# A change to a kernel

A Trainium2 kernel in Tile. Each change is traced through the code before it is run; then its result is given, and at the end why.

## The reference

~~~python
import jax, jax.numpy as jnp
from jax import lax
import numpy as np
D_MODEL = 1024
BATCH = 1
SEQ = 2048
DEPTH = 1
CHUNK = 64
Q_BLOCK = 2 * CHUNK
CONV_WIDTH = 31
D_CONV = D_MODEL // 2
SB_HEADS = 8
SB_HEAD_DIM = 64
D_SB = SB_HEADS * SB_HEAD_DIM
EPS = 1e-6
IN_SIZES = (2 * D_CONV, D_CONV, D_SB, D_SB, D_SB, D_SB, D_MODEL, D_MODEL)
D_IN = sum(IN_SIZES)
IN_SPLITS = tuple(int(i) for i in np.cumsum(IN_SIZES)[:-1])
kernel_name = "hybrid_conformer_conv_stickbreaking_gated"
def rms_norm(x, g):
    xf = x.astype(jnp.float32)
    y = xf * lax.rsqrt(jnp.mean(xf * xf, axis=-1, keepdims=True) + EPS)
    return (y * g.astype(jnp.float32)).astype(x.dtype)
def layer_norm(x, g, b):
    xf = x.astype(jnp.float32)
    mu = jnp.mean(xf, axis=-1, keepdims=True)
    xc = xf - mu
    var = jnp.mean(xc * xc, axis=-1, keepdims=True)
    y = xc * lax.rsqrt(var + EPS) * g.astype(jnp.float32) + b.astype(jnp.float32)
    return y.astype(x.dtype)
def conformer_conv_branch(glu_in, gate, w_dw, b_dw, ln_g, ln_b, w_proj):
    a, b = jnp.split(glu_in, 2, axis=-1)
    u = a * jax.nn.sigmoid(b)
    u = lax.conv_general_dilated(
        u, w_dw[:, None, :].astype(u.dtype), window_strides=(1,),
        padding=[(CONV_WIDTH - 1, 0)],
        dimension_numbers=("NWC", "WIO", "NWC"),
        feature_group_count=D_CONV) + b_dw
    u = layer_norm(u, ln_g, ln_b)
    u = jax.nn.silu(u) * jax.nn.silu(gate)
    return u @ w_proj
def stick_breaking_attention(q, k, v):
    scale = SB_HEAD_DIM ** -0.5
    seq = q.shape[1]
    outs = []
    for start in range(0, seq, Q_BLOCK):
        end = start + Q_BLOCK
        qb = q[:, start:end]
        kb = k[:, :end]
        vb = v[:, :end]
        z = jnp.einsum("bqhd,bkhd->bhqk", qb, kb,
                       preferred_element_type=jnp.float32) * scale
        t_idx = start + jnp.arange(Q_BLOCK)[:, None]
        s_idx = jnp.arange(end)[None, :]
        mask = s_idx < t_idx
        log_beta = jax.nn.log_sigmoid(z)
        log_1m_beta = jnp.where(mask, log_beta - z, 0.0)
        suffix = lax.cumsum(log_1m_beta, axis=3, reverse=True) - log_1m_beta
        weights = jnp.where(mask, jnp.exp(log_beta + suffix), 0.0)
        outs.append(jnp.einsum("bhqk,bkhd->bqhd", weights.astype(v.dtype), vb))
    return jnp.concatenate(outs, axis=1)
def head_rms_norm(x, g):
    xf = x.astype(jnp.float32)
    y = xf * lax.rsqrt(jnp.mean(xf * xf, axis=-1, keepdims=True) + EPS)
    return (y * g.astype(jnp.float32)).astype(x.dtype)
def setup_inputs(seed: int = 0) -> dict:
    key = jax.random.key(seed)
    ks = jax.random.split(key, 16)
    f32 = jnp.float32
    x = jax.random.normal(ks[0], (BATCH, SEQ, D_MODEL), f32)
    c = jax.random.normal(ks[1], (BATCH, D_MODEL), f32)
    w_ada = jax.random.normal(ks[2], (DEPTH, D_MODEL, 3 * D_MODEL), f32) * (0.1 * D_MODEL ** -0.5)
    b_small = 0.02 * jax.random.normal(ks[3], (DEPTH, 3 * D_MODEL), f32)
    b_ada = b_small + jnp.concatenate(
        [jnp.zeros((DEPTH, 2 * D_MODEL), f32), jnp.ones((DEPTH, D_MODEL), f32)], axis=-1)
    norm_g = 1.0 + 0.02 * jax.random.normal(ks[4], (DEPTH, D_MODEL), f32)
    w_in = jax.random.normal(ks[5], (DEPTH, D_MODEL, D_IN), f32) * D_MODEL ** -0.5
    q_gain = 1.0 + 0.02 * jax.random.normal(ks[6], (DEPTH, SB_HEAD_DIM), f32)
    k_gain = 1.0 + 0.02 * jax.random.normal(ks[7], (DEPTH, SB_HEAD_DIM), f32)
    w_dw = jax.random.normal(ks[8], (DEPTH, CONV_WIDTH, D_CONV), f32) * CONV_WIDTH ** -0.5
    b_dw = 0.02 * jax.random.normal(ks[9], (DEPTH, D_CONV), f32)
    ln_g = 1.0 + 0.02 * jax.random.normal(ks[10], (DEPTH, D_CONV), f32)
    ln_b = 0.02 * jax.random.normal(ks[11], (DEPTH, D_CONV), f32)
    w_conv_out = jax.random.normal(ks[12], (DEPTH, D_CONV, D_MODEL), f32) * D_CONV ** -0.5
    w_sb_out = jax.random.normal(ks[13], (DEPTH, D_SB, D_MODEL), f32) * D_SB ** -0.5
    w_out = jax.random.normal(ks[14], (DEPTH, D_MODEL, D_MODEL), f32) * D_MODEL ** -0.5
    return {"x": x, "c": c, "w_ada": w_ada, "b_ada": b_ada, "norm_g": norm_g, "w_in": w_in,
            "q_gain": q_gain, "k_gain": k_gain, "w_dw": w_dw, "b_dw": b_dw, "ln_g": ln_g,
            "ln_b": ln_b, "w_conv_out": w_conv_out, "w_sb_out": w_sb_out, "w_out": w_out}
def reference(x, c, w_ada, b_ada, norm_g, w_in, q_gain, k_gain, w_dw, b_dw, ln_g, ln_b,
              w_conv_out, w_sb_out, w_out):
    bsz, seq, _ = x.shape
    c_act = jax.nn.silu(c)
    for l in range(DEPTH):
        mod = c_act @ w_ada[l] + b_ada[l]
        shift, scale, gate = jnp.split(mod[:, None, :], 3, axis=-1)
        h = rms_norm(x, norm_g[l]) * (1.0 + scale) + shift
        u = h @ w_in[l]
        glu_in, gate_a, q, k, v, gate_b, m_a, m_b = jnp.split(u, IN_SPLITS, axis=-1)
        y_a = conformer_conv_branch(glu_in, gate_a, w_dw[l], b_dw[l], ln_g[l], ln_b[l], w_conv_out[l])
        q = head_rms_norm(q.reshape(bsz, seq, SB_HEADS, SB_HEAD_DIM), q_gain[l])
        k = head_rms_norm(k.reshape(bsz, seq, SB_HEADS, SB_HEAD_DIM), k_gain[l])
        v = v.reshape(bsz, seq, SB_HEADS, SB_HEAD_DIM)
        o = stick_breaking_attention(q, k, v).reshape(bsz, seq, D_SB)
        y_b = (o * jax.nn.silu(gate_b)) @ w_sb_out[l]
        y = jax.nn.sigmoid(m_a) * y_a + jax.nn.sigmoid(m_b) * y_b
        x = x + gate * (y @ w_out[l])
    return x
_drawn_inputs = setup_inputs
def setup_inputs(seed=0):
    import zlib
    import numpy as np
    out = dict(_drawn_inputs(seed))
    spreads = {}
    factors = {'norm_g': 6.537, 'q_gain': 8.0, 'k_gain': 8.0, 'b_dw': 7.866, 'ln_g': 8.0, 'ln_b': 8.0}
    for name, (base, spread) in spreads.items():
        noise = np.random.default_rng([zlib.crc32(name.encode()), seed]).standard_normal(out[name].shape)
        drawn = base * np.exp(spread * noise) if base else spread * noise
        out[name] = __import__('jax').numpy.asarray(drawn.astype(out[name].dtype))
    for name, factor in factors.items():
        out[name] = (out[name] * factor).astype(out[name].dtype)
    return out
~~~

## The kernel

This version passes the check below. Parts that the changes do not touch are left out, as marked.

~~~python
from contextlib import ExitStack
import concourse.bass as bass
import concourse.tile as tile
from concourse import mybir
from concourse.masks import make_identity
from concourse._compat import with_exitstack
F32 = mybir.dt.float32
F32R = mybir.dt.float32r
BF16 = mybir.dt.bfloat16
I32 = mybir.dt.int32
AF = mybir.ActivationFunctionType
ALU = mybir.AluOpType
AX = mybir.AxisListType
PSUM = bass.MemoryType.PSUM
DRAM = bass.MemoryType.DRAM
P = 128
SEQ = 2048
D = 1024
KC = D // P
CH = 512
NCH = SEQ // CH
NTB = SEQ // P
DC = 512
JC = DC // P
CW = 31
NH = 8
HD = 64
EPS = 1e-6
MAGIC = 0x5F3759DF
NXT = 8
NWA = 3
RATE = 4
NP = 3
LATE = 600
B_GLU_A, B_GLU_B, B_GA = 0, 4, 8
B_GB, B_MA, B_MB = 24, 28, 36
def f(ap):
    return ap.bitcast(F32)
@with_exitstack
def trunk_kernel(
# ... lines 41 to 48 left out
    w_in: bass.AP,
    w_qkv: bass.AP,
    q_gain: bass.AP,
    k_gain: bass.AP,
# ... lines 53 to 55 left out
    ln_b: bass.AP,
    w_cs: bass.AP,
    w_out: bass.AP,
    out_t: bass.AP,
):
    nc = tc.nc
    cp = ctx.enter_context(tc.tile_pool(name="cp", bufs=1))
    dp = ctx.enter_context(tc.tile_pool(name="dp", bufs=1, space=DRAM))
    def dram(name, shape, dt):
        return dp.tile(shape, dt, name=name, tag=name)
    def rsqrt(pool, v, n, tag, pool_eng=False):
        y = pool.tile([P, n], F32, tag=tag + "y", name=tag + "y")
        t = pool.tile([P, n], F32, tag=tag + "t", name=tag + "t")
        (nc.gpsimd if pool_eng else nc.vector).tensor_scalar(
            out=y.bitcast(I32), in0=v.bitcast(I32), scalar1=-0.5, scalar2=MAGIC,
            op0=ALU.mult, op1=ALU.add)
        for _ in range(3):
            if pool_eng:
                nc.gpsimd.tensor_tensor(out=t, in0=y, in1=y, op=ALU.mult)
                nc.gpsimd.tensor_tensor(out=t, in0=t, in1=v, op=ALU.mult)
                nc.gpsimd.tensor_scalar(out=t, in0=t, scalar1=-0.5, scalar2=1.5,
                                        op0=ALU.mult, op1=ALU.add)
                nc.gpsimd.tensor_tensor(out=y, in0=t, in1=y, op=ALU.mult)
            else:
                nc.vector.scalar_tensor_tensor(out=t, in0=y, scalar=-0.5, in1=y,
                                               op0=ALU.mult, op1=ALU.mult)
# ... lines 82 to 85 left out
    def split_into(src, hi, lo, lo_eng=None):
        for o in range(0, 1024, CH):
            s = slice(o, o + CH)
            wl = wpa.tile([P, CH], F32, tag="wl", name="wl", bufs=2)
            nc.sync.dma_start(wl, src[:, s])
            nc.scalar.copy(out=hi[:, s], in_=wl)
            (lo_eng or nc.gpsimd).tensor_tensor(out=lo[:, s], in0=wl, in1=f(hi[:, s]),
                                                op=ALU.subtract)
    def load_piece(pool, src):
        hi = pool.tile([P, 1024], F32R, tag="whi", name="whi")
        lo = pool.tile([P, 1024], F32R, tag="wlo", name="wlo")
        split_into(src, hi, lo)
        return hi, lo
    pin = [False]
    def mm(*a, **k):
        i = nc.tensor.matmul(*a, **k)
        if pin[0]:
            tc.keep_in_program_order(i)
    def tr(*a):
        i = nc.tensor.transpose(*a)
        if pin[0]:
            tc.keep_in_program_order(i)
    def mm3(ps, whi, wlo, rhi, rlo, start, stop):
        mm(ps, whi, rhi, start=start, stop=False)
        mm(ps, whi, rlo, start=False, stop=False)
        mm(ps, wlo, rhi, start=False, stop=stop)
    def dense(ps, w, rhs, nk, k0=0):
        whi, wlo = w
        rhi, rlo = rhs
        for kc in range(nk):
            s = slice((k0 + kc) * P, (k0 + kc + 1) * P)
            mm3(ps, whi[:, s], wlo[:, s], rhi[kc], rlo[kc], kc == 0, kc == nk - 1)
    ident = cp.tile([P, P], F32, name="ident")
    make_identity(nc, ident)
    invc = cp.tile([P, 1], F32, name="invc")
    nc.gpsimd.memset(invc, 1.0 / DC)
    kst_d = [[dram(f"kst{h}_{g}", [P, CH], F32) for g in range(NCH)] for h in range(NH)]
    qst_d = [[dram(f"qst{h}_{g}", [P, CH], F32) for g in range(NCH)] for h in range(NH)]
# ... lines 124 to 131 left out
    wpa = ctx.enter_context(tc.tile_pool(name="wpa", bufs=2))
    hst = ExitStack()
    hp = hst.enter_context(tc.tile_pool(name="hp", bufs=1))
    hT_ = {}
    def h_tiles(pool, g):
        hT_[g] = tuple([pool.tile([P, CH], F32R, name=f"h{p}{kc}_{g}") for kc in range(KC)]
                       for p in ("hi", "lo"))
    def hT(g):
        return hT_[g]
    ORDER = list(reversed(range(NCH)))
    for g in ORDER[:3]:
        h_tiles(hp, g)
    with ExitStack() as s1:
        sm = s1.enter_context(tc.tile_pool(name="sm1", reuse_waits="tile", bufs=2,
                                           side="right"))
        def load_const(ap, n, name):
            t = sm.tile([P, n], F32, name=name, bufs=1)
            nc.sync.dma_start(t, ap)
            return t
        npiece = [0]
        def piece(src):
            npiece[0] += 1
            return load_piece(wpb if npiece[0] % 3 == 0 else wpa, src)
        def nat_mm(ps, w2, b, half, i, kc, start, stop):
            rh, rl = hT(b)
            t = slice((2 * half + i) * P, (2 * half + i + 1) * P)
            w = slice((kc % 4) * 256, (kc % 4 + 1) * 256)
            wh, wl = w2[kc // 4][0][:, w], w2[kc // 4][1][:, w]
            mm(ps[:, i, :], rh[kc][:, t], wh, start=start, stop=False)
            mm(ps[:, i, :], rh[kc][:, t], wl, start=False, stop=False)
            mm(ps[:, i, :], rl[kc][:, t], wh, start=False, stop=stop)
        def nat_tile(pd, w2, b, half):
            ps = pd.tile([P, 2, 256], F32, tag="pd", name="pd")
            for i in range(2):
                for kc in range(KC):
                    nat_mm(ps, w2, b, half, i, kc, kc == 0, kc == KC - 1)
            return ps
        sq_ = ExitStack()
        qp = sq_.enter_context(tc.tile_pool(name="qp", reuse_waits="tile", bufs=1, side="right"))
        pd = sq_.enter_context(tc.tile_pool(name="pd1", reuse_waits="tile", bufs=5, space=PSUM))
        pt = sq_.enter_context(tc.tile_pool(name="pt1", reuse_waits="tile", bufs=3, space=PSUM))
        mod = sm.tile([P, 24], F32, name="mod", bufs=1)
        gate = cp.tile([P, KC], F32, name="gate")
        def mod_col(j, ca, wa):
            nc.sync.dma_start(wa, w_ada[j])
            nc.vector.scalar_tensor_tensor(out=wa, in0=wa, scalar=1.0, in1=ca,
                                           op0=ALU.mult, op1=ALU.mult,
                                           accum_out=mod[:, j:j + 1])
        todo = []
        deferred = []
        def tick():
            for d in deferred:
                d[0] -= 1
            while deferred and deferred[0][0] <= 0:
                deferred.pop(0)[1]()
            pump(RATE)
        def pump(n):
            with tc.high_priority(offset=-LATE):
                for _ in range(min(n, len(todo))):
                    todo.pop(0)()
        def qk_group(grp, isk, chunks=ORDER, w2=None, ps0=None, eng=nc.gpsimd, tmp=None):
            w2 = w2 or ps0 or [piece(w_qkv[grp, i]) for i in range(2)]
            h4 = (grp % 2) * 4
            dst = kst_d if isk else qst_d
            for b in chunks:
                ssq = sm.tile([P, 4, 4], F32, tag="ssq", name="ssq")
                qn = qp.tile([P, 4, 4, HD], F32, tag="qn", name="qn", bufs=2)
                for half in range(2):
                    tb = slice(2 * half, 2 * half + 2)
                    ps = ps0[half] if ps0 else nat_tile(pd, w2, b, half)
                    nc.scalar.copy(out=qn[:, tb].rearrange("p t h d -> p t (h d)"), in_=ps)
                    if tmp is not None:
                        sq = tmp.tile([P, 8, HD], F32, tag="sqv", name="sqv", bufs=1)
                        qh = qn[:, tb].rearrange("p t h d -> p (t h) d")
                        nc.vector.tensor_tensor(out=sq, in0=qh, in1=qh, op=ALU.mult)
                        nc.vector.tensor_reduce(
                            out=ssq[:, tb].rearrange("p t h -> p (t h)"), in_=sq, axis=AX.X,
                            op=ALU.add)
                    else:
                        sq = qp.tile([P, HD], F32, tag="sqq", name="sqq", bufs=2)
                        for i in range(2):
                            for h in range(4):
                                nc.scalar.activation(
                                    out=sq, in_=qn[:, 2 * half + i, h, :], func=AF.Square,
                                    accum_out=ssq[:, 2 * half + i, h:h + 1])
                    tick()
                v = sm.tile([P, 16], F32, tag="qv", name="qv")
                eng.tensor_scalar(out=v, in0=ssq.rearrange("p t h -> p (t h)"),
                                        scalar1=1.0 / HD, scalar2=EPS,
                                        op0=ALU.mult, op1=ALU.add)
                r = rsqrt(sm, v, 16, "qr", eng is nc.gpsimd)
                q3 = qn.rearrange("p t h d -> p (t h) d")
                eng.tensor_tensor(out=q3, in0=q3,
                                        in1=r.unsqueeze(2).to_broadcast([P, 16, HD]),
                                        op=ALU.mult)
                for pr in range(2):
                    deferred.append([3 + pr, lambda qn=qn, b=b, pr=pr:
                                     transposed(qn, pr, dst, h4, b, isk)])
        def transposed(qn, pr, dst, h4, b, isk):
            if True:
                ps = pt.tile([P, CH], F32, tag="pt", name="pt")
# ... lines 233 to 236 left out
                hi = cvp.tile([P, CH], F32R, tag="qhi", name="qhi", bufs=1)
                lo = cvp.tile([P, CH], F32R, tag="qlo", name="qlo", bufs=1)
                if isk:
                    nc.scalar.mul(hi, ps, gain)
                    nc.vector.scalar_tensor_tensor(out=lo, in0=ps, scalar=gain, in1=f(hi),
                                                   op0=ALU.mult, op1=ALU.subtract)
                else:
                    nc.scalar.copy(out=hi, in_=ps)
                    nc.vector.tensor_tensor(out=lo, in0=ps, in1=f(hi), op=ALU.subtract)
# ... lines 246 to 250 left out
        a_s = sm.tile([P, KC], F32, name="a_s", bufs=1)
        b_s = sm.tile([P, KC], F32, name="b_s", bufs=1)
        def xn_pair(tb0, pool, bufs, pool_eng=False):
            ss = sm.tile([P, 2], F32, tag="ss", name="ss")
            xs = []
            for i in range(2):
                xt = pool.tile([P, D], F32, tag="xt", name="xt", bufs=bufs)
                nc.sync.dma_start(xt, x_n[(tb0 + i) * P:(tb0 + i + 1) * P, :])
                sq = pool.tile([P, D], BF16, tag="sq", name="sq", bufs=1)
                nc.scalar.activation(out=sq, in_=xt, func=AF.Square, accum_out=ss[:, i:i + 1])
                xs.append(xt)
            nc.vector.tensor_scalar(out=ss, in0=ss, scalar1=1.0 / D, scalar2=EPS,
                                    op0=ALU.mult, op1=ALU.add)
            r = rsqrt(sm, ss, 2, "nx", pool_eng)
            for i in range(2):
                nc.vector.tensor_scalar(out=xs[i], in0=xs[i], scalar1=r[:, i:i + 1],
                                        scalar2=None, op0=ALU.mult)
            return xs
        def x_block(xs, kc):
            n = len(xs) * P
            ps = pt.tile([P, CH], F32, tag="pt", name="pt")
            for i, xt in enumerate(xs):
                tr(ps[:, i * P:(i + 1) * P], xt[:, kc * P:(kc + 1) * P], ident)
            return ps[:, :n]
        def modulate(src, hf, g, o, kc, act, lo_eng):
            t = slice(o, o + src.shape[1])
            hi, lo = (h[kc][:, t] for h in hT(g))
            a_, b_ = a_s[:, kc:kc + 1], b_s[:, kc:kc + 1]
            if act[0]:
                nc.scalar.activation(out=hf, in_=src, func=AF.Identity, scale=a_, bias=b_)
            else:
                nc.vector.tensor_scalar(out=hf, in0=src, scalar1=a_, scalar2=b_,
                                        op0=ALU.mult, op1=ALU.add)
            if act[1]:
                nc.scalar.copy(out=hi, in_=hf)
            else:
                nc.vector.tensor_copy(hi, hf)
            lo_eng.tensor_tensor(out=lo, in0=hf, in1=f(hi), op=ALU.subtract)
        def h_half(g, o, pool, bufs):
            xs = xn_pair(4 * g + o, pool, bufs)
            for kc in range(KC):
                hf = pool.tile([P, CH], F32, tag="hf", name="hf", bufs=4)[:, :2 * P]
                modulate(x_block(xs, kc), hf, g, o * P, kc, (1, 0),
                         nc.vector if kc % 4 == 0 else nc.gpsimd)
        with tc.tile_pool(name="hx", reuse_waits="tile", bufs=1) as hx:
            g0 = ORDER[0]
            w2_q1 = [(hx.tile([P, D], F32R, name=f"w1h{i}"), hx.tile([P, D], F32R, name=f"w1l{i}"))
                     for i in range(2)]
            crow = hx.tile([P, D], F32, tag="wa", name="crow", bufs=NWA)[0:1]
            nc.sync.dma_start(crow, c)
            one = sm.tile([1, 1], F32, name="one", bufs=1)
            nc.gpsimd.memset(one, 1.0)
            ca = hx.tile([P, D], F32, name="ca", bufs=1)
            xs = xn_pair(4 * g0, hx, NXT)
            for o in range(0, D, CH):
                s = slice(o, o + CH)
                ps = pt.tile([P, CH], F32, tag="pt", name="pc")
                mm(ps, one.to_broadcast([1, P]), crow[:, s], start=True, stop=True)
                nc.scalar.activation(out=ca[:, s], in_=ps, func=AF.Sigmoid)
                nc.vector.tensor_tensor(out=ca[:, s], in0=ps, in1=ca[:, s], op=ALU.mult)
            xs += xn_pair(4 * g0 + 2, hx, NXT, True)
            ba = load_const(b_ada, 24, "ba")
            ng = load_const(norm_g, KC, "ng")
            ba1 = sm.tile([P, KC], F32, name="ba1", bufs=1)
# ... lines 315 to 317 left out
            qk_ps = [[pd.tile([P, 2, 256], F32, tag="pd", name="pd") for _ in range(2)]
                     for _ in range(2)]
            for kc in range(KC):
                for j in (8 + kc, kc):
                    mod_col(j, ca, hx.tile([P, D], F32, tag="wa", name="wa", bufs=NWA))
                if kc < 2:
                    w2_q0.append(load_piece(wpa, w_qkv[0, kc]))
                elif kc < 4:
                    split_into(w_qkv[1, kc - 2], *w2_q1[kc - 2])
                nc.vector.tensor_tensor(out=b_s[:, kc:kc + 1], in0=mod[:, kc:kc + 1],
                                        in1=ba[:, kc:kc + 1], op=ALU.add)
                nc.vector.scalar_tensor_tensor(out=a_s[:, kc:kc + 1], in0=mod[:, 8 + kc:9 + kc],
                                               scalar=ba1[:, kc:kc + 1], in1=ng[:, kc:kc + 1],
                                               op0=ALU.add, op1=ALU.mult)
                modulate(x_block(xs, kc), hx.tile([P, CH], F32, tag="hf", name="hf", bufs=4),
                         g0, 0, kc, (1, 1),
                         nc.gpsimd if kc < KC - 1 else nc.vector)
                for half in range(2):
                    for i in range(2):
                        nat_mm(qk_ps[0][half], w2_q0, g0, half, i, kc,
                               kc == 0 and i == 0, kc == KC - 1 and i == 1)
            for kc in range(KC):
                for half in range(2):
                    for i in range(2):
                        nat_mm(qk_ps[1][half], w2_q1, g0, half, i, kc,
                               kc == 0 and i == 0, kc == KC - 1 and i == 1)
            for o in (0, 2):
                h_half(ORDER[1], o, hx, NXT)
            qk_group(0, False, ORDER[:1], ps0=qk_ps[0], eng=nc.vector, tmp=hx)
            qk_group(1, False, ORDER[:1], ps0=qk_ps[1], eng=nc.vector, tmp=hx)
            for o in (0, 2):
                h_half(ORDER[2], o, hx, NXT)
        h0 = hst.enter_context(tc.tile_pool(name="h0", reuse_waits="tile", bufs=1))
        h_tiles(h0, ORDER[3])
        wpb = s1.enter_context(tc.tile_pool(name="wpb", reuse_waits="tile", bufs=1))
        with tc.tile_pool(name="hz", reuse_waits="tile", bufs=1) as hz:
            for o in (0, 2):
                h_half(ORDER[3], o, hz, 4)
            wdw = load_const(w_dw, JC * CW, "wdw")
            bdw = load_const(b_dw, JC, "bdw")
            lng = load_const(ln_g, JC, "lng")
# ... lines 359 to 362 left out
        with tc.tile_pool(name="cvp", reuse_waits="tile", bufs=2, side="right") as cvp:
            HALF = SEQ // 2
            ca = cvp.tile([P, D], F32, name="ca", bufs=1)
            nc.sync.dma_start(ca, c.to_broadcast([P, D]))
            sg = cvp.tile([P, D], F32, tag="accp", name="cs", bufs=1)
            nc.scalar.activation(out=sg, in_=ca, func=AF.Sigmoid)
            nc.vector.tensor_tensor(out=ca, in0=ca, in1=sg, op=ALU.mult)
            def conv_half(j, g, u):
                acc = {}
                w0 = j * CW
                def tap(k):
                    s = CW - 1 - k
                    wk = wdw[:, w0 + k:w0 + k + 1]
                    if k < NP:
                        if k == 0:
                            acc["p"] = cvp.tile([P, HALF], F32, tag="accp", name="accp", bufs=1)
# ... lines 379 to 382 left out
                        for o in range(0, HALF, CH):
                            t = cvp.tile([P, CH], F32, tag="tmp", name="tmp", bufs=1)
                            nc.scalar.mul(t, u[:, s + o:s + o + CH], wk)
                            nc.gpsimd.tensor_tensor(out=acc["p"][:, o:o + CH], in0=t,
                                                    in1=acc["p"][:, o:o + CH], op=ALU.add)
                        return
                    us = u[:, s:s + HALF]
                    if k == NP:
                        acc["v"] = cvp.tile([P, HALF], F32, tag="acc", name="acc")
                        nc.vector.tensor_scalar(out=acc["v"], in0=us, scalar1=wk,
                                                scalar2=None if NP else bdw[:, j:j + 1],
                                                op0=ALU.mult, **({} if NP else {"op1": ALU.add}))
                    else:
                        nc.vector.scalar_tensor_tensor(out=acc["v"], in0=us, scalar=wk,
                                                       in1=acc["v"], op0=ALU.mult, op1=ALU.add)
                def last():
                    if NP:
                        nc.vector.tensor_tensor(out=acc["v"], in0=acc["v"], in1=acc["p"],
                                                op=ALU.add)
                    nc.sync.dma_start(cv_d[j][g], acc["v"])
                ks = []
                a_, b_ = list(range(NP)), list(range(NP, CW))
                while a_ or b_:
                    if a_ and len(a_) * (CW - NP) >= len(b_) * NP:
                        ks.append(a_.pop(0))
                    else:
                        ks.append(b_.pop(0))
                for k in ks:
                    todo.append(lambda k=k: tap(k))
                todo.append(last)
            def glu(j):
                us = {}
                w = piece(w_in[B_GLU_B + j])
                for g in ORDER:
                    hf_, o = g // 2, (g % 2) * CH
                    if hf_ not in us:
                        us[hf_] = cvp.tile([P, HALF + CW - 1], F32, tag="u", name="u", bufs=4)
                    ps = pd.tile([P, CH], F32, tag="pd", name="pd")
# ... lines 421 to 423 left out
                w = piece(w_in[B_GLU_A + j])
                nc.gpsimd.memset(us[1][:, HALF:], 0.0)
                for g in ORDER:
                    hf_, o = g // 2, (g % 2) * CH
                    u = us[hf_][:, o:o + CH]
                    ps = pd.tile([P, CH], F32, tag="pd", name="pd")
# ... lines 430 to 436 left out
            def silu_block(blk, dst, after=None):
                w = piece(w_in[blk])
                for g in range(NCH):
                    ps = pd.tile([P, CH], F32, tag="pd", name="pd")
                    dense(ps, w, hT(g), KC)
                    sg = cvp.tile([P, CH], F32, tag="sg", name="sg", bufs=1)
                    nc.scalar.activation(out=sg, in_=ps, func=AF.Sigmoid)
                    nc.vector.tensor_tensor(out=sg, in0=ps, in1=sg, op=ALU.mult)
                    nc.sync.dma_start(dst[g], sg)
                    tick()
            qk_group(0, False, ORDER[1:], w2_q0, eng=nc.vector)
            pin[0] = True
            glu(0)
            for kc in range(KC):
                todo.insert(2 * kc, lambda kc=kc: mod_col(
                    16 + kc, ca, qp.tile([P, D], F32, tag="qn", name="wa", bufs=2)))
# ... lines 453 to 456 left out
            silu_block(B_GA + 1, ga_d[1])
            qk_group(1, False, ORDER[1:])
            glu(2)
            qk_group(2, True)
            glu(3)
            silu_block(B_GA + 2, ga_d[2])
            qk_group(3, True)
            silu_block(B_GA + 3, ga_d[3])
            silu_block(B_GB, gb_d[0])
# ... lines 466 to 469 left out
        with ExitStack() as sl:
            vp = sl.enter_context(tc.tile_pool(name="vp", reuse_waits="tile", bufs=1,
                                               side="right"))
            lp = sl.enter_context(tc.tile_pool(name="lnp", reuse_waits="tile", bufs=1,
                                               side="right"))
            pd = sl.enter_context(tc.tile_pool(name="pd1b", reuse_waits="tile", bufs=5,
                                               space=PSUM))
            pm = sl.enter_context(tc.tile_pool(name="pm1", reuse_waits="tile", bufs=1,
                                               space=PSUM))
            ones = lp.tile([P, P], F32, name="ones")
            nc.gpsimd.memset(ones, 1.0)
            onesr = lp.tile([P, P], F32R, name="onesr")
            nc.vector.tensor_scalar(out=onesr, in0=ones, scalar1=1.0 / DC, scalar2=None,
                                    op0=ALU.mult)
            def ln_load(g):
                cs = slice((g % 2) * CH, (g % 2 + 1) * CH)
                cv = []
                for j in range(JC):
                    t = lp.tile([P, CH], F32, tag=f"cv{j}", name=f"cv{j}", bufs=2)
                    nc.sync.dma_start(t, cv_d[j][g // 2][:, cs])
                    cv.append(t)
                return cv
            def presum(tiles):
                t1 = lp.tile([P, CH], F32, tag="t1", name="t1")
                t2 = lp.tile([P, CH], F32, tag="t2", name="t2")
                nc.gpsimd.tensor_tensor(out=t1, in0=tiles[0], in1=tiles[1], op=ALU.add)
                nc.vector.tensor_tensor(out=t2, in0=tiles[2], in1=tiles[3], op=ALU.add)
                nc.vector.tensor_tensor(out=t1, in0=t1, in1=t2, op=ALU.add)
                return t1
            def diag(cols):
                dg = lp.tile([P, 4, P], F32, tag="dg", name="dg", bufs=1)
                for i in range(4):
                    nc.vector.tensor_scalar(out=dg[:, i, :], in0=ident, scalar1=cols[:, i:i + 1],
                                            scalar2=None, op0=ALU.mult)
                return dg
            def spread(dg):
                pb_ = pm.tile([P, CH], F32, tag="psb", name="psb")
                for i in range(4):
                    mm(pb_[:, i * P:(i + 1) * P], ones, dg[:, i, :],
                                     start=True, stop=True)
                return pb_
            def mean_in(cv):
                t1 = presum(cv)
                hl = lp.tile([P, 2, CH], F32R, tag="hl", name="hl")
                nc.scalar.copy(out=hl[:, 0, :], in_=t1)
                nc.vector.tensor_tensor(out=hl[:, 1, :], in0=t1, in1=f(hl[:, 0, :]),
                                        op=ALU.subtract)
                return hl
            def ln_all():
# ... lines 519 to 522 left out
                for n_, g in enumerate(ORDER):
                    mub = pm.tile([P, CH], F32, tag="psb", name="mub")
# ... lines 525 to 529 left out
                    for j in range(JC):
                        nc.vector.tensor_tensor(out=cv[j], in0=cv[j], in1=mub, op=ALU.subtract)
                        sq = lp.tile([P, CH], F32, tag=f"sq{j}", name=f"sq{j}")
# ... lines 533 to 538 left out
                    vs = pm.tile([P, 4], F32, tag="pst", name="pst")
                    for i in range(4):
                        mm(vs[:, i:i + 1], t1[:, i * P:(i + 1) * P], invc, start=True, stop=True)
                    va = sm.tile([P, 4], F32, tag="va", name="va")
# ... lines 543 to 549 left out
                    for j in range(JC):
# ... lines 551 to 555 left out
                        gt = lp.tile([P, CH], F32, tag="gt", name="gt")
                        nc.sync.dma_start(gt, ga_d[j][g])
                        sg = lp.tile([P, CH], F32, tag=f"sq{j}", name="lsg")
# ... lines 559 to 567 left out
            def v_group(grp):
                w2 = [piece(w_qkv[grp, i]) for i in range(2)]
                h4 = (grp % 2) * 4
                for b in ORDER:
                    st = vp.tile([P, 4, 4, 2, HD], F32R, tag="st", name="st")
# ... lines 573 to 583 left out
            def gate_b(j):
                w = piece(w_in[B_GB + j])
                for g in ORDER:
                    ps = pd.tile([P, CH], F32, tag="pd", name="pd")
                    dense(ps, w, hT(g), KC)
                    sg = lp.tile([P, CH], F32, tag="vsg", name="vsg", bufs=2)
                    nc.scalar.activation(out=sg, in_=ps, func=AF.Sigmoid)
                    nc.vector.tensor_tensor(out=sg, in0=ps, in1=sg, op=ALU.mult)
                    nc.sync.dma_start(gb_d[j][g], sg)
                    next(ln, None)
# ... lines 594 to 601 left out
    with ExitStack() as s2:
        at = s2.enter_context(tc.tile_pool(name="at", reuse_waits="tile", bufs=1, side="right"))
        pd = s2.enter_context(tc.tile_pool(name="pd2", reuse_waits="tile", bufs=2, space=PSUM))
        pz = s2.enter_context(tc.tile_pool(name="pz", reuse_waits="tile", bufs=2, space=PSUM))
        pw = s2.enter_context(tc.tile_pool(name="pw", reuse_waits="tile", bufs=2, space=PSUM))
        pa = s2.enter_context(tc.tile_pool(name="pa", reuse_waits="tile", bufs=2, space=PSUM))
        sc = []
        for qb in range(4):
            sc.append(at.tile([P, CH + 1], F32, name=f"sc{qb}"))
            nc.vector.memset(sc[qb], 1.0)
        tri = at.tile([P, CH], BF16, name="tri")
        nc.gpsimd.memset(tri, 1.0)
        nc.gpsimd.affine_select(out=tri, in_=tri, pattern=[[-1, CH]], compare_op=ALU.is_ge,
                                fill=0.0, base=0, channel_multiplier=1)
        blocks = []
        for j in range(KC):
            blocks.append((B_MA + j, ma_d[j]))
            blocks.append((B_MB + j, mb_d[j]))
        def filler():
            nxt = load_piece(wpa, w_in[blocks[0][0]])
            for i, (blk, dst) in enumerate(blocks):
                whi, wlo = nxt
                for g in range(NCH):
                    ps = pd.tile([P, CH], F32, tag="pd", name="pd")
                    rhi, rlo = hT(g)
                    for kc in range(KC):
                        s = slice(kc * P, (kc + 1) * P)
                        mm3(ps, whi[:, s], wlo[:, s], rhi[kc], rlo[kc], kc == 0, kc == KC - 1)
                        if kc == KC - 1:
                            sg = at.tile([P, CH], F32, tag="fsg", name="fsg", bufs=2)
                            nc.scalar.activation(out=sg, in_=ps, func=AF.Sigmoid)
                            nc.sync.dma_start(dst[g], sg)
                            if g == 0 and i + 1 < len(blocks):
                                nxt = load_piece(wpa, w_in[blocks[i + 1][0]])
                        yield
        kt, vt = {}, {}
        st = {}
        def z_stage(h, rc, g, qb):
            diag = g == rc
            if qb == 0:
                if rc == 0:
                    kt[g] = at.tile([P, CH], F32R, tag=f"kt{g}", name=f"kt{g}")
                    nc.sync.dma_start(f(kt[g]), kst_d[h][g])
                    vt[g] = at.tile([P, 4, P], F32R, tag=f"vt{g}", name=f"vt{g}")
                    nc.sync.dma_start(f(vt[g]), vst_d[h][g])
                if diag:
                    q1 = at.tile([P, CH], F32R, tag="q1", name="q1", bufs=2)
                    q2 = at.tile([P, CH], F32R, tag="q2", name="q2", bufs=2)
# ... lines 650 to 654 left out
            q1, q2 = s_["q"]
            lo = qb * P if diag else 0
            zlo = min(lo, 256)
            qs = slice(qb * P, (qb + 1) * P)
            z = pz.tile([P, CH], F32, tag="z", name="z")
            mm(z[:, zlo:], q1[:, qs], kt[g][:, zlo:], start=True, stop=False)
            mm(z[:, zlo:], q2[:, qs], kt[g][:, zlo:], start=False, stop=True)
            w = at.tile([P, CH], F32, tag="w", name="w", bufs=7)
            nc.scalar.activation(out=w[:, lo:], in_=z[:, lo:], func=AF.Sigmoid, scale=HD ** -0.5)
            nc.scalar.activation(out=z[:, lo:], in_=z[:, lo:], func=AF.Sigmoid,
                                 scale=-HD ** -0.5)
            s = sc[qb]
            if not diag:
                nc.vector.tensor_copy(s[:, 0:1], s[:, CH:CH + 1])
                nc.vector.tensor_tensor_scan(
                    out=s[:, 1:], data0=z, data1=w, initial=s[:, 0:1],
                    op0=ALU.mult, op1=ALU.bypass)
            else:
                nc.vector.tensor_tensor_scan(
                    out=s[:, lo + 1:], data0=z[:, lo:], data1=tri[:, :CH - lo], initial=1.0,
                    op0=ALU.mult, op1=ALU.max)
            nc.gpsimd.tensor_tensor(out=w[:, lo:], in0=w[:, lo:], in1=s[:, lo:CH], op=ALU.mult)
            if diag:
                nc.gpsimd.affine_select(
                    out=w[:, lo:lo + P], in_=w[:, lo:lo + P], pattern=[[1, P]],
                    compare_op=ALU.is_gt, fill=0.0, base=0, channel_multiplier=-1)
            s_["w"][g, qb] = w
        def av_stage(h, rc, g, kb, v_):
            diag = g == rc
            s_ = st[h, rc]
            if diag and kb == 3:
                s_["av"] = pa.tile([P, CH], F32, tag="av", name="av")
            av = s_["av"]
            n = (kb + 1) * P if diag else CH
            pT = pw.tile([P, CH], F32, tag="pT", name="pT")
            for qb in range(n // P):
                tr(pT[:, qb * P:(qb + 1) * P],
                                    s_["w"][g, qb][:, kb * P:(kb + 1) * P], ident)
            thi = at.tile([P, CH], F32R, tag="thi", name="thi", bufs=2)
            tlo = at.tile([P, CH], F32R, tag="tlo", name="tlo", bufs=2)
            if n == P:
                nc.gpsimd.memset(f(thi[:, P:2 * P]), 0.0)
                nc.gpsimd.memset(f(tlo[:, P:2 * P]), 0.0)
            with tc.high_priority(offset=200):
                nc.scalar.copy(out=thi[:, :n], in_=pT[:, :n])
                nc.vector.tensor_tensor(out=tlo[:, :n], in0=pT[:, :n], in1=f(thi[:, :n]),
                                        op=ALU.subtract)
            return max(n, 2 * P), av, thi, tlo
        def av_mm(h, rc, g, kb, v_, n, av, thi, tlo):
            mm(av[:, :n], v_[:, kb, :], thi[:, :n],
                             start=(g == rc and kb == 3), stop=False)
            mm(av[:, :n], v_[:, kb, :], tlo[:, :n],
                             start=False, stop=(g == NCH - 1 and kb == 0))
            if g == NCH - 1 and kb == 0:
                lo_, hi_ = slice(0, HD), slice(HD, P)
                a, b = (lo_, hi_) if h % 2 == 0 else (hi_, lo_)
                oc = at.tile([P, CH], F32, tag="fsg", name="oc", bufs=2)
                nc.scalar.copy(out=oc[a], in_=av[b])
                nc.vector.tensor_tensor(out=oc[a], in0=av[a], in1=oc[a], op=ALU.add)
                nc.sync.dma_start(o_d[h // 2][rc][a], oc[a])
        wcs, wo = {}, {}
        def resident(pool, src, name):
            hi = pool.tile([P, 1024], F32R, name=name + "h")
            lo = pool.tile([P, 1024], F32R, name=name + "l")
            split_into(src, hi, lo, nc.vector)
            return hi, lo
        def io(name):
            return yp.tile([P, CH], F32, tag="io", name=name, bufs=4)
        def split_z(o, t):
            nc.scalar.copy(out=t[:, 0, :], in_=o)
            nc.vector.tensor_tensor(out=t[:, 1, :], in0=o, in1=f(t[:, 0, :]), op=ALU.subtract)
        def load_za(ch):
            z = []
            for kc in range(JC):
                t = yp.tile([P, 2, CH], F32R, tag=f"za{kc}", name=f"za{kc}")
                o = io("n")
                nc.sync.dma_start(o, za_d[kc][ch])
                split_z(o, t)
                z.append(t)
            return [t[:, 0, :] for t in z], [t[:, 1, :] for t in z]
        def load_zb(ch):
            z = []
            for kc in range(JC):
                t = yp.tile([P, 2, CH], F32R, tag=f"zb{kc}", name=f"zb{kc}")
                o = io("o")
                gb = io("gb")
                nc.sync.dma_start(o, o_d[kc][ch])
                nc.sync.dma_start(gb, gb_d[kc][ch])
                nc.gpsimd.tensor_tensor(out=o, in0=o, in1=gb, op=ALU.mult)
                split_z(o, t)
                z.append(t)
            return [t[:, 0, :] for t in z], [t[:, 1, :] for t in z]
        def y_tiles(ch, za, zb, psum, y):
            for j in range(KC):
                ma = io("ma")
                mb = io("mb")
                nc.sync.dma_start(ma, ma_d[j][ch])
                nc.sync.dma_start(mb, mb_d[j][ch])
                ps = []
                whi, wlo = wcs[j]
                for i, (rhi, rlo) in enumerate((za, zb)):
                    ps.append(psum("p" + "12"[i]))
                    for kc in range(JC):
                        s = slice((i * JC + kc) * P, (i * JC + kc + 1) * P)
                        mm3(ps[i], whi[:, s], wlo[:, s], rhi[kc], rlo[kc], kc == 0,
                            kc == JC - 1)
                        if i == 0 or kc < JC - 1:
                            yield
                nc.vector.tensor_tensor(out=ma, in0=ps[0], in1=ma, op=ALU.mult)
                nc.vector.tensor_tensor(out=mb, in0=ps[1], in1=mb, op=ALU.mult)
                nc.vector.tensor_tensor(out=ma, in0=ma, in1=mb, op=ALU.add)
                hi = yp.tile([P, CH], F32R, tag=f"yh{j}", name=f"yh{j}")
                lo = yp.tile([P, CH], F32R, tag=f"yl{j}", name=f"yl{j}")
                nc.scalar.copy(out=hi, in_=ma)
                nc.vector.tensor_tensor(out=lo, in0=ma, in1=f(hi), op=ALU.subtract)
                y[0].append(hi)
                y[1].append(lo)
                yield
        def out_tile(ch, j, y, psum):
            ts_ = slice(ch * CH, (ch + 1) * CH)
            xt = io("xt")
            nc.sync.dma_start(xt, x_t[j][:, ts_])
            ps = psum("po")
            dense(ps, wo[j], y, KC)
            nc.vector.scalar_tensor_tensor(out=xt, in0=ps, scalar=gate[:, j:j + 1], in1=xt,
                                           op0=ALU.mult, op1=ALU.add)
            nc.sync.dma_start(out_t[j][:, ts_], xt)
        fill = filler()
        units = [(h, rc, g) for h in range(NH) for rc in range(NCH) for g in range(rc, NCH)]
        NF = 2 * KC * NCH * KC
        LAST = 4 * len(units) - 18
        PRE = 14
        LAG = 4
        nf = ny = 0
        prev = held = ygen = wr = yp = None
        y = ([], [])
        psum = lambda n: pd.tile([P, CH], F32, tag="pd", name=n)
        while nf < PRE:
            next(fill)
            nf += 1
        for n_, u in enumerate(units + [None]):
            r = [None] * 4
            p = prev[0] if prev else None
            def T(kb):
                if p:
                    r[kb] = av_stage(*p, kb, prev[1])
            def AV(kb):
                if p:
                    av_mm(*p, kb, prev[1], *r[kb])
            def others(q, half):
                nonlocal nf, ny, ygen, wr, yp
                while nf < min(NF, PRE + (2 * q + half + 1) * (NF - PRE) // (2 * LAST)):
                    next(fill)
                    nf += 1
                if q == LAST - 8 and not half:
                    wcs[0] = load_piece(wpa, w_cs[0])
                if q == LAST and not half:
                    hst.close()
                    wr = s3.enter_context(tc.tile_pool(name="wr", reuse_waits="tile", bufs=1))
                    yp = s3.enter_context(tc.tile_pool(name="yp", reuse_waits="tile", bufs=1))
                    za = load_za(0)
                    zb = load_zb(0)
                    wcs[1] = load_piece(wpa, w_cs[1])
                    for j in range(2, KC):
                        wcs[j] = resident(wr, w_cs[j], f"wc{j}")
                    ygen = y_tiles(0, za, zb, lambda n: psum(n), y)
                if q >= LAST + LAG:
                    next(ygen)
                    ny += 1
            for i in range(4):
                if u is not None:
                    z_stage(*u, i)
                others(4 * n_ + i, 0)
                if i == 0:
                    if held:
                        av_mm(*held)
                elif i == 1:
                    T(3)
                    T(2)
                elif i == 2:
                    AV(3)
                    T(1)
                others(4 * n_ + i, 1)
                if i == 2:
                    AV(2)
                    T(0)
                elif i == 3:
                    AV(1)
                    held = (*p, 0, prev[1], *r[0]) if p else None
            prev = (u, vt[u[2]]) if u is not None else None
        av_mm(*held)
        while ny % 8:
            next(ygen)
            ny += 1
        pin[0] = False
    with s3:
        wor = s3.enter_context(tc.tile_pool(name="wor", reuse_waits="tile", bufs=1, side="right"))
        pd = s3.enter_context(tc.tile_pool(name="pd3", reuse_waits="tile", bufs=2, space=PSUM))
        psum = lambda n: pd.tile([P, CH], F32, tag=n, name=n, bufs=4 if n == "po" else 2)
        for ch in range(NCH):
# ... lines 855 to 862 left out
            for j in range(KC):
                if ch == 0:
                    wo[j] = resident(wr if j == 0 else wor, w_out[j], f"wo{j}")
                out_tile(ch, j, y, psum)
def _layout(i):
    import numpy as np
    A = {k: np.asarray(v) for k, v in i.items()}
# ... lines 870 to 875 left out
    return [
# ... lines 877 to 882 left out
        ("w_in", blk(wi, KC, 44)),
        ("w_qkv", cc(qkv).reshape(6, 2, P, 1024)),
        ("q_gain", np.concatenate([A["q_gain"][0]] * 2)[:, None]),
        ("k_gain", np.concatenate([A["k_gain"][0]] * 2)[:, None]),
# ... lines 887 to 889 left out
        ("ln_b", col(A["ln_b"][0], JC)),
        ("w_cs", blk(np.concatenate([A["w_conv_out"][0], A["w_sb_out"][0]]), KC, KC)),
        ("w_out", blk(A["w_out"][0], KC, KC)),
    ]
def kernel(**inputs):
    import numpy as np
    import concourse.bacc as bacc
    from concourse.bass_utils import run_bass_kernel_spmd
    nc = bacc.Bacc("TRN2", target_bir_lowering=False, num_devices=1)
    arrays, args = {}, []
    for name, a in _layout(inputs):
        arrays[f"in_{name}_dram"] = a
        args.append(nc.dram_tensor(f"in_{name}_dram", a.shape, mybir.dt.from_np(a.dtype),
                                   kind="ExternalInput").ap())
    args.append(nc.dram_tensor("out_0_dram", (KC, P, SEQ), F32, kind="ExternalOutput").ap())
    with tile.TileContext(nc) as tc:
        trunk_kernel(tc, *args)
    r = run_bass_kernel_spmd(nc, [arrays], core_ids=[0])
# ... lines 908 to 910 left out
~~~

## The check

Each version is built for the chip and then run in the instruction-level simulator with its race detector on. The run must end, and the outputs must be finite and agree with the reference within bounds. A version can fail by a data race, a semaphore race, a deadlock, NaN or inf, wrong values, a read of memory that it has not written, or a refusal by the build. The simulator fills memory that was never written with NaN and refuses most reads of bytes that still belong to an earlier tile. Tile gives a tile its slot at its first write; tiles of one tag take their slots in the order in which the code first writes them, while other ready work may be reordered; a deadlock over slots is found when the kernel is built. The race detector takes semaphore waits and drains, with what follows from them, as order. Queue order serves between TensorE's matmuls and transposes, except in the row-tile case below; on another engine it does not order a compute instruction's write after an earlier compute instruction's read, whatever the distance. It also counts as data races, when nothing orders them, two engines on one PSUM bank and 32-partition quadrant, reads included; two matmuls from different row tiles of one tiling mode into one bank and quadrant; and two Pool instructions in which different Q7 cores both read or both write the same 16 partitions, the cores being counted from each operand's start partition. A wait on an engine's compute instruction covers its earlier compute instructions. Most reads of SBUF or PSUM bytes last written under another tensor's name are refused, padding included.

## Change 1, to the kernel above

~~~diff
--- before.py
+++ after.py
@@ -695,7 +695,7 @@
             if n == P:
                 nc.gpsimd.memset(f(thi[:, P:2 * P]), 0.0)
                 nc.gpsimd.memset(f(tlo[:, P:2 * P]), 0.0)
-            with tc.high_priority(offset=200):
+            with tc.high_priority(offset=80):
                 nc.scalar.copy(out=thi[:, :n], in_=pT[:, :n])
                 nc.vector.tensor_tensor(out=tlo[:, :n], in0=pT[:, :n], in1=f(thi[:, :n]),
                                         op=ALU.subtract)
@@ -746,6 +746,9 @@
             return [t[:, 0, :] for t in z], [t[:, 1, :] for t in z]
         def y_tiles(ch, za, zb, psum, y):
             for j in range(KC):
+                for i in range(2, min(KC, j + 3)):
+                    if i not in wcs:
+                        wcs[i] = resident(wr, w_cs[i], f"wc{i}")
                 ma = io("ma")
                 mb = io("mb")
                 nc.sync.dma_start(ma, ma_d[j][ch])
@@ -782,9 +785,15 @@
         fill = filler()
         units = [(h, rc, g) for h in range(NH) for rc in range(NCH) for g in range(rc, NCH)]
         NF = 2 * KC * NCH * KC
-        LAST = 4 * len(units) - 18
+        LAST = 4 * len(units) - 22
         PRE = 14
         LAG = 4
+        own = [(1.2 if u[1] == u[2] else 1.7) + (2.2 if p[1] == p[2] else 3.4)
+               for u, p in zip(units, units[:1] + units)]
+        share = [max(own) + 20 - own[q // 4] for q in range(LAST)]
+        due = [PRE]
+        for q in range(2 * LAST):
+            due.append(due[-1] + share[q // 2] * (NF - PRE) / (2 * sum(share)))
         nf = ny = 0
         prev = held = ygen = wr = yp = None
         y = ([], [])
@@ -803,7 +812,7 @@
                     av_mm(*p, kb, prev[1], *r[kb])
             def others(q, half):
                 nonlocal nf, ny, ygen, wr, yp
-                while nf < min(NF, PRE + (2 * q + half + 1) * (NF - PRE) // (2 * LAST)):
+                while nf < (int(due[2 * q + half + 1] + 0.001) if q < LAST else NF):
                     next(fill)
                     nf += 1
                 if q == LAST - 8 and not half:
@@ -815,8 +824,6 @@
                     za = load_za(0)
                     zb = load_zb(0)
                     wcs[1] = load_piece(wpa, w_cs[1])
-                    for j in range(2, KC):
-                        wcs[j] = resident(wr, w_cs[j], f"wc{j}")
                     ygen = y_tiles(0, za, zb, lambda n: psum(n), y)
                 if q >= LAST + LAG:
                     next(ygen)
~~~

### Trace

1. The diff, hunk by hunk.
 - a) `tc.high_priority(offset=200)` becomes `offset=80` around the copies from PSUM `pT` into `thi` and `tlo`.
 - b) `y_tiles` now makes the `wcs[i]` residents lazily, for `i` from 2 to `min(KC, j + 3) - 1`, in pool `wr` through `wl`.
 - c) `LAST` goes from `4 * len(units) - 18` to `- 22`. `own`, `share` and `due` are new Python lists.
 - d) The filler quota uses `due` instead of a linear formula.
 - e) The loop that loaded `wcs[2..7]` at `q == LAST` is removed.

2. Hunk a. The offset changes scheduling priority only. The `pT` transposes, the `nc.scalar.copy` and the `nc.vector.tensor_tensor` still read and write the same tiles, and Tile derives the semaphores from those accesses. Tags `thi`, `tlo` and `pT` keep their first-write order. No access is added, so this closes.

3. Hunk b, who writes `wcs` before it is read.
 - `y_tiles` at j = 0 takes `range(2, 3)` and makes `wcs[2]`; j = 1 makes `wcs[3]`; j = 5 makes `wcs[7]`; j = 6 and 7 make nothing.
 - `whi, wlo = wcs[j]` at j = 2 uses an entry made at j = 0. `wcs[0]` and `wcs[1]` still come from `load_piece`.
 - `wr` is assigned before the generator first runs, and it is nonlocal in `others`.
 - Names `wc2` to `wc7` are each made once. Their shapes and `split_into(..., nc.vector)` are unchanged, with legal SBUF operands.
 Every resident is written under its own name before its first matmul.

4. Space for b and e. `wr` holds the same six pairs of 8 KiB plus `wo0`, and `yp` holds the same tags. No tile is added, so no sum grows.

5. Hunk c, index bounds.
 - There are 8 heads with 4 + 3 + 2 + 1 = 10 units each, so 80 units. `LAST` was 302 and becomes 298.
 - `own` has 80 entries, because `zip` stops at `units`. `share` reads `own[q // 4]` up to 297 // 4 = 74.
 - `due` has 1 + 596 entries. The highest index used is 2·297 + 1 + 1 = 596, which exists.

6. Hunk d, the quota.
 - `max(own)` is 1.7 + 3.4 = 5.1, so shares lie between 20 and 21.7 and progress is nearly even.
 - `due` starts at 14 and ends at 512 up to rounding; `int(512 + 0.001)` is 512.
 - The filler has 16 blocks × 4 chunks × 8 = 512 yields, so `next(fill)` never runs past its end.
 - At q = 298 the filler is complete before `hst.close()`, so no later matmul reads the `h` tiles.

7. Slots of `wpa` at q = `LAST - 8` = 290. The quota there is about 14 + 498·581/596 ≈ 499. Block 15 was loaded at filler step 14·32 + 8 = 456, and block 14 ended at 480. `wcs[0]` therefore takes block 14's slot after its last reader. `wcs[1]` at q = 298 comes after all filler reads. No cycle over slots appears here.

8. Steps of `ygen`. It starts at q = 302 and the last q is 323, so 22·2 = 44 steps run, then `while ny % 8` reaches 48. Each j yields 4 + 3 + 1 = 8 times, so six j are finished and both `p1` and `p2` are consumed at the stop. The 64 yields are not exhausted. The remaining j run after `s2` through left-out lines.

9. What else sits at q == `LAST`? `load_za(0)` and `load_zb(0)` run there, now at q = 298: n_ = 74, i = 2, half 0. `load_zb` does `nc.sync.dma_start(o, o_d[kc][ch])` for kc 0 to 3 with ch = 0. Question: are all of `o_d[0..3][0]` written by then?

10. The last writer of `o_d[3][0]` is head 7, rc 0.
 - Its units are (7,0,0) to (7,0,3), indices 70 to 73. The store sits in `av_mm` under `if g == NCH - 1 and kb == 0`, so it belongs to unit 73 with kb = 0.
 - Unit 73 becomes `prev` for n_ = 74. There `AV(3)` and `AV(2)` run at i = 2 and `AV(1)` at i = 3. kb = 0 is only saved: `held = (*p, 0, prev[1], *r[0])` at the end of i = 3.
 - `av_mm(*held)` runs at n_ = 75, i = 0, after `others(300, 0)`, hence at q = 300.
 The load at q = 298 is issued before the store at q = 300. With the old value, 302, the load came two quarters after it.

11. Which bytes are concerned? For h = 7, `h % 2` is 1, so `a` is `slice(HD, P)`: rows 64 to 127 of `o_d[3][0]`. Head 6 (unit 63, finished at n_ = 65) wrote only rows 0 to 63. No other printed line writes the upper rows for rc 0. The DRAM tile's declaration is among the left-out lines, but the printed writers are these two.

12. Could Tile repair the order? Its dependencies follow the order in which accesses are traced. The traced read precedes the traced write, so the pair becomes a write after a read: the store waits for the load. A schedule that made the load wait for the store would contradict that edge. `LAG = 4` delays only the generator's steps, not `load_za(0)` and `load_zb(0)`. So the 64 upper rows are read unwritten on every schedule.

13. Consequence. `o` is loaded with never-written DRAM bytes, multiplied by `gb` on Pool, split by `split_z` into `zb3`, and contracted in `mm3` for every j of chunk 0. If the read itself were let through, its NaN fill would spread to all of output chunk 0. `load_za` reads `za_d`, stored in the earlier phase, so it is unaffected. `ma_d` and `mb_d` are complete by q = 298.

14. Weighing. Hunks a, b, d and e close. The move of `LAST` to 298 pulls `load_zb(0)` ahead of head 7's store to `o_d[3][0]`, with certainty. The forecast is a read of memory never written, with NaN as the neighbouring way of reporting the same fault.

Verdict before the run: it reads memory that it has not written, or goes out of bounds (chance of passing: 3 in 100).

### Result

The version produced NaN or inf.

~~~text
NonfiniteError: o3_0_295 has 32768 nan elements, 50%
~~~

## Trying a fix

Steps 9 to 11 found it. `o3_0_295` is `o_d[3][0]`; its 32768 NaN elements, 50%, are the 64 × 512 upper rows. The repair must trace `load_zb(0)` after `av_mm(*held)` at q = 300 and before `next(ygen)` at 302, so q = 301 keeps `LAST`.

~~~diff
--- before.py
+++ after.py
@@ -822,7 +822,8 @@
                     wr = s3.enter_context(tc.tile_pool(name="wr", reuse_waits="tile", bufs=1))
                     yp = s3.enter_context(tc.tile_pool(name="yp", reuse_waits="tile", bufs=1))
+                    wcs[1] = load_piece(wpa, w_cs[1])
+                if q == LAST + LAG - 1 and not half:
                     za = load_za(0)
                     zb = load_zb(0)
-                    wcs[1] = load_piece(wpa, w_cs[1])
                     ygen = y_tiles(0, za, zb, lambda n: psum(n), y)
                 if q >= LAST + LAG:
~~~

At q = 301 the store of head 7's rows is already traced, so the load waits for it. The generator exists one quarter before its first `next`, and `yp` has been open since 298. No tile is added, and the `io` tiles keep their order. The step count still reaches 48. What remains is a fault hidden behind the NaN, most likely in the left-out lines that finish chunk 0. Chance of passing: 88 in 100.

The patched version passed the check.

The run confirms that chunk 0 agrees once `load_zb(0)` is traced at q = 301; the patched version was not run on a chip. The patch cures the fault: the load now follows the store and waits for it. It gives up lead: the loads stood four quarters before the first `next(ygen)` and now stand one. `load_za(0)` could have stayed at `LAST`, and q = 300, half 1, would also do.

## Why change 1 failed

The deciding rule is program order in the code: Tile makes a read wait only for writes traced before it, and a store traced later becomes a write after a read. Before the change `LAST` was 302, two quarters after the deferred store at q = 300, so the load was traced after the store and waited for it. A chip would be harmed too: it would contract whatever those DRAM bytes held into chunk 0 (not run).

The trace in hindsight. The cause was right. Steps 9 to 12 decided it, and they hold. Step 14's ranking is false: "The forecast is a read of memory never written, with NaN as the neighbouring way of reporting": the run reported NaN, not a refused read. Step 13 had foreseen NaN if the read were let through, and the result shows which report this load gives. Step 11 left the declaration of `o_d` open as a left-out line; the message's name and half-tile count fit its reading. The patched version, which keeps `LAST` at 298 and the other hunks, passed with them.

To carry over. When a constant moves a prefetch earlier in a software-pipelined loop, recompute the step at which the last producer of each loaded DRAM tile is issued, including a store deferred to the next iteration. A load traced before its store is never made to wait for it.
